# A change to a kernel

A Trainium2 kernel in raw Bass. Each change is traced through the code before it is run; then its result is given, and at the end why.

## The inputs

From the reference program:

~~~python
D_MODEL = 2048
BATCH = 1
SEQ = 256
DEPTH = 2
FFN_HIDDEN = ((8 * D_MODEL + 3 * 256 - 1) // (3 * 256)) * 256
SC_WIDTH = D_MODEL // 2
SC_KERNEL = 3
DN_HEADS = 8
DN_HEAD_DIM = 128
DN_WIDTH = DN_HEADS * DN_HEAD_DIM
DN_CONV = 4
DN_CHUNK = 64
HY_WIDTHS = [SC_WIDTH, SC_WIDTH, SC_WIDTH, 3 * DN_WIDTH, DN_WIDTH, DN_HEADS, DN_HEADS]
HY_COLS = sum(HY_WIDTHS)
NSA_HEADS = 16
NSA_KV_HEADS = 4
NSA_HEAD_DIM = 128
NSA_KV_WIDTH = NSA_KV_HEADS * NSA_HEAD_DIM
CMP_BLOCK = 32
CMP_STRIDE = 16
CMP_HIDDEN = 2 * NSA_HEAD_DIM
SEL_BLOCK = 64
N_SELECT = 16
WINDOW = 512
SEL_Q_BLOCK = 16
WIN_Q_BLOCK = 128
NSA_WIDTHS = [NSA_HEADS * NSA_HEAD_DIM] + [NSA_KV_WIDTH] * 6 + [3 * NSA_HEADS]
NSA_COLS = sum(NSA_WIDTHS)
ATTN_SCALE = NSA_HEAD_DIM ** -0.5
ROPE_THETA = 10000.0
LN_EPS = 1e-5
NORM_EPS = 1e-6
NEG_INF = -1e30
DEEPNORM_ALPHA = (2 * DEPTH) ** 0.25
DEEPNORM_BETA = (8 * DEPTH) ** -0.25
N_EVEN = (DEPTH + 1) // 2
N_ODD = DEPTH // 2
~~~

The reference program's inputs, by name, type and shape:

~~~text
x: float32 [1, 256, 2048]
positions: int32 [1, 256]
ln_mix_g: float32 [2, 2048]
ln_mix_b: float32 [2, 2048]
ln_ffn_g: float32 [2, 2048]
ln_ffn_b: float32 [2, 2048]
ffn_w_in: float32 [2, 2048, 11264]
ffn_w_out: float32 [2, 5632, 2048]
hy_w_in: float32 [1, 2048, 7184]
sc_conv_w: float32 [1, 3, 1024]
dn_conv_w: float32 [1, 4, 3072]
dn_a_log: float32 [1, 8]
dn_dt_bias: float32 [1, 8]
dn_norm_w: float32 [1, 128]
hy_w_out: float32 [1, 2048, 2048]
nsa_w_in: float32 [1, 2048, 5168]
cmp_pos_k: float32 [1, 32, 128]
cmp_w1_k: float32 [1, 4096, 256]
cmp_w2_k: float32 [1, 256, 128]
cmp_pos_v: float32 [1, 32, 128]
cmp_w1_v: float32 [1, 4096, 256]
cmp_w2_v: float32 [1, 256, 128]
nsa_w_out: float32 [1, 2048, 2048]
~~~

## The kernel

This version passes the check below. Parts that the changes do not touch are left out, as marked.

~~~python
from contextlib import ExitStack
import numpy as np
import concourse.bass as bass
from concourse import mybir
F32 = mybir.dt.float32
F32R = mybir.dt.float32r
I32 = mybir.dt.int32
ALU = mybir.AluOpType
ACT = mybir.ActivationFunctionType
AX = mybir.AxisListType
ds = bass.ds
P = 128
D = 2048
KT = D // P
SEQ = 256
NT = SEQ // P
# ... lines 17 to 23 left out
NH, NG = 16, 4
HPG = NH // NG
DH = 128
CMPB, STRIDE = 32, 16
NCMP = SEQ // STRIDE - CMPB // STRIDE + 1
# ... lines 29 to 33 left out
SCALE = DH ** -0.5
# ... lines 35 to 46 left out
        self.slab, self.chunk = {}, {}
# ... lines 48 to 56 left out
def trunk(nc, x_in, positions, ln_mix_g, ln_mix_b, ln_ffn_g, ln_ffn_b, ffn_w_in, ffn_w_out,
# ... lines 58 to 61 left out
    S, C = plan.slab, plan.chunk
    ctx = ExitStack()
    with ctx:
        def sem(name):
            return ctx.enter_context(nc.semaphore(name))
        place = [16512]
        def sb(name, shape, dt=F32, offset=None):
            size = 4 * int(np.prod(shape[1:]))
            if offset is None:
                offset = place[0]
                place[0] += (size + 31) // 32 * 32
            return nc.alloc_sbuf_tensor_at(name, shape, dt, offset=offset)
        raw = sb("raw", [P, RAW_SLOTS, 2048])
        w_hi = sb("w_hi", [P, HL_SLOTS, 1024], F32R)
        w_lo = sb("w_lo", [P, HL_SLOTS, 1024], F32R)
        xt_hi = sb("xt_hi", [P, KT, SEQ], F32R)
# ... lines 78 to 83 stand in the diff
        big = sb("big", [P, 12288])
        yt = sb("yt", [P, KT, SEQ])
        gb_at = place[0]
        gb = sb("gb", [P, 2, D])
# ... lines 88 to 100 left out
        sm = sb("sm", [P, 16, 16])
# ... lines 102 to 117 left out
        gb_flat = gb[:, :, :].rearrange("p a n -> p (a n)")
        def dn_tile(n):
            base, m = (gb_flat, n) if n < 8 else (vT_flat, n - 8)
# ... lines 121 to 136 left out
        qT = part(NH * SEQ, "p (h t) -> p h t", h=NH)
# ... lines 138 to 144 left out
        neg_cmp = part(NT * NCMP, "p (t n) -> p t n", t=NT)
        ok_cmp = part(NT * NCMP, "p (t n) -> p t n", t=NT)
# ... lines 147 to 153 left out
        cosb = yt_flat[:, 3072:3328].rearrange("p (t n) -> p t n", t=NT)
        sinb = yt_flat[:, 3328:3584].rearrange("p (t n) -> p t n", t=NT)
        cosc = yt_flat[:, 3584:3712]
        sinc = yt_flat[:, 3712:3840]
# ... lines 158 to 168 stand in the diff
        blk_at = (gb_at, big_at)
        blk_hi = [sb(f"blk_hi{b}", [P, blk_w], F32R, offset=blk_at[b]) for b in range(2)]
        blk_lo = [sb(f"blk_lo{b}", [P, blk_w], F32R, offset=blk_at[b] + 4 * D) for b in range(2)]
        spare_at = (big_at, big_at + 4 * 4096)
# ... lines 173 to 175 left out
        def pair(c):
            return bank[2 * (c % 2)], bank[2 * (c % 2) + 1]
        slab_in = [sem(f"slab_in{n}") for n in range(RAW_SLOTS)]
        w_hi_ready, w_lo_ready = sem("w_hi_ready"), sem("w_lo_ready")
        half_used = sem("half_used")
        a_hi_ready, a_lo_ready = sem("a_hi_ready"), sem("a_lo_ready")
        pair_free = [sem(f"pair_free{n}") for n in range(2)]
        sp_ready = [sem(f"sp_ready{n}") for n in range(4)]
        sp_free = [sem(f"sp_free{n}") for n in range(4)]
        x_in_sem, xt_in, small_in, nsa_in, w2_in = sem("x_in_sem"), [sem(f"xt_in{q}") for q in range(4)], sem("small_in"), sem("nsa_in"), sem("w2_in")
# ... lines 186 to 194 left out
        for_act, for_pe, from_act, gb_free = sem("for_act"), sem("for_pe"), sem("from_act"), sem("gb_free")
        block = ctx.enter_context(nc.Block())
        def pair(c):
            return bank[2 * (c % 2)], bank[2 * (c % 2) + 1]
        K, n_uses = {}, 0
        def uses(names):
            nonlocal n_uses
            for name in names:
                K[name] = n_uses
                n_uses += 1
# ... lines 205 to 216 left out
        for hh in range(2):
            uses([("ks", hh), ("qs", hh)])
        uses([("o", 0, hh) for hh in range(2)] + [("v", 1, hh) for hh in range(2)] + [("o", 1, hh) for hh in range(2)])
        uses([("y", t, hh) for t in range(NT) for hh in range(2)])
# ... lines 221 to 233 stand in the diff
            eng.wait_ge(sp_ready[K[name] % 4], at(K[name] // 4 + 1, i, per // 4))
# ... lines 235 to 241 stand in the diff
            return acc_bank(n, 1, q) if t else acc_bank(n, 0, (2, 3, 1, 2)[q])
        spared = {}
        for n, (name, kts) in enumerate(OUTER):
# ... lines 245 to 259 left out
        def wait_sp_read(eng, name):
            eng.wait_ge(sp_free[K[name] % 4], K[name] // 4 + 1)
# ... lines 262 to 266 left out
        FP, n_fp = {}, 0
        def hands(names):
            nonlocal n_fp
            for name in names:
                n_fp += 1
                FP[name] = n_fp
        hands([("g",)])
        hands([("rows", t, hh) for t, hh in units])
        for n in range(len(BLOCKS)):
# ... lines 276 to 281 stand in the diff
                if s >= RAW_SLOTS:
                    sp.wait_ge(w_lo_ready, at(2 * (s - RAW_SLOTS) + 2, i, 2 * per))
                sp.dma_start(view(raw[:, s % RAW_SLOTS, :]), src).then_inc(slab_in[s % RAW_SLOTS], 16)
# ... lines 285 to 292 left out
            def chunk(s, w, col, i=None, per=0):
                for quad in range(4):
                    slab(s + quad, cols(w, quad, col), as_in, i, per)
            def outer(name, w, n):
                with sp.Fori(0, n // 4) as i:
                    for j in range(4):
                        slab(S[name] + j, w[ds(i * 512 + j * P, P), :], lambda v: v, i, 4)
# ... lines 300 to 308 left out
            for quad in range(4):
                v = slice(4 * quad, 4 * quad + 4)
                sp.dma_start(yt[:, v, :], x_by_feature[:, v, :]).then_inc(xt_in[quad], 16)
# ... lines 312 to 316 left out
            small("ba", w)
            for j in range(2):
                for n, lo in enumerate((SC, 2 * SC, 0)):
# ... lines 320 to 336 stand in the diff
                chunk(S["vs"], w, slice(3072 + CH, 3072 + 2 * CH))
                for b, name in enumerate(("kc", "vc")):
                    chunk(S[name], w, slice(2048 + b * CH, 2048 + (b + 1) * CH))
                    if b == 0:
                        small("gates", w)
                for b, w1 in enumerate((cmp_w1_k, cmp_w1_v)):
                    for q in range(4):
                        slab(S["w1"] + 4 * b + q, w1[0][q * 1024:(q + 1) * 1024, :].rearrange("(l p) n -> p l n", p=P),
                             lambda v: v.rearrange("p (l n) -> p l n", l=8))
                for n, col in enumerate((0, 2, 3)):
# ... lines 347 to 353 stand in the diff
                sp.wait_ge(out_ready, n + 1)
                sp.dma_start(out[0, t * P:(t + 1) * P, col], x[:, t, col]).then_inc(out_done, 16)
            sp.wait_ge(out_done, 16 * len(pieces))
        @block.gpsimd
        def _(pool):
            def bcast(ap, n):
                return ap.rearrange("(a n) -> a n", a=1).to_broadcast([P, n])
            count = [0]
            def own(ins):
                count[0] += 1
                ins.then_inc(pool_chain, 1)
                pool.wait_ge(pool_chain, count[0])
            def select(ap, pattern, base, mult, fill):
                own(pool.affine_select(out=ap, in_=ap, pattern=pattern, compare_op=ALU.is_ge, fill=fill,
                                       base=base, channel_multiplier=mult))
            own(pool.memset(ident[:, :], 0.0))
            pool.affine_select(out=ident[:, :], in_=ident[:, :], pattern=[[-1, P]], compare_op=ALU.not_equal, fill=1.0,
                               base=0, channel_multiplier=1).then_inc(ident_ready, 1)
# ... lines 372 to 388 left out
            def layer_norm(n, g, b):
                pool.wait_ge(gb_free, n + 1)
# ... lines 391 to 424 left out
        def _(act):
            h_next = [0]
            def halves(count, i=None, per=0):
                for _ in range(count):
                    h = h_next[0]
                    if h >= 2 * total_slabs:
                        return
                    if h % 2 == 0:
                        act.wait_ge(slab_in[h // 2 % RAW_SLOTS], at(16 * (h // 2 // RAW_SLOTS + 1), i, 2 * per))
                    if slot_before(h) is not None:
                        act.wait_ge(half_used, at(slot_before(h) + 1, i, per))
                    act.activation(weights_of(h)[0], half_of(h), ACT.Copy).then_inc(w_hi_ready, 1)
                    h_next[0] += 1
# ... lines 438 to 440 left out
                h_next[0] += (n - 1) * per_halves
            def chunk_in(c, i=None, per=0):
                act.wait_ge(half_used, at(chunk_end[c], i, 16 * per))
                return pair(c)
            def early_split(name, kt):
                act.wait_ge(half_used, 2 * S[name])
                act.activation(xt_hi[:, kt, :], outer_src(name)[:, kt, :], ACT.Copy).then_inc(a_hi_ready, 1)
            def late_halves(name, n):
                for kt in range(EARLY[name]):
                    if kt < n - EARLY[name]:
                        early_split(name, EARLY[name] + kt)
                    halves(1)
                for kt in range(EARLY[name], n):
                    halves(2 if kt < n - 2 else n - 1 - kt)
            def outer(name, n, between=None):
                src = outer_src(name)
                def split(kt, i=None):
                    act.wait_ge(half_used, at(2 * (S[name] + kt) - 6, i, 8))
                    col = kt if i is None else ds(i * 4 + kt, 1)
# ... lines 460 to 474 left out
            def root(n, t):
                act.wait_ge(var_ready, NT * n + t + 1)
                act.activation(rstd[:, t:t + 1], mv[:, t, 1:2], ACT.Sqrt, bias=eps_ln[:, :]).then_inc(std_ready, 1)
            def normalise(n, t):
                act.wait_ge(nmr_ready, NT * n + t + 1)
                for c in range(2):
                    v = x[:, t, c * D // 2:(c + 1) * D // 2]
                    act.activation(v, v, ACT.Identity, bias=nmr[:, t:t + 1], scale=rstd[:, t:t + 1]).then_inc(x_normed, 1)
            def turned_hi(n, t, q):
                kts, tok = feature(t, q)
                if q % 2:
                    act.wait_ge(xT_ready, turn_no(n, t, q))
                    src = turned_bank(n, t, q)
                    for a in range(4):
                        kt = 4 * q + a
                        ins = act.activation(yt[:, kt, tok], src[:, a * P:(a + 1) * P], ACT.Identity,
                                             bias=lnT[:, 1, kt:kt + 1], scale=lnT[:, 0, kt:kt + 1])
# ... lines 492 to 515 left out
            def ffn(layer):
                c0, k0 = C[f"ffn{layer}"], K[("ffn", layer, 0)]
                n_sg = layer * (FFN // CH)
                def gate(c, n, i=None):
# ... lines 520 to 524 left out
                    ins.then_inc(pair_free[c % 2], 1)
                def put_hT(k, f, i=None):
                    for a in range(2):
                        act.wait_ge(sp_ready[(k + a) % 4], at((k + a) // 4 + 1, i, 1))
                        col = slice(f + 2 * a, f + 2 * a + 2) if i is None else ds(i * 8 + f + 2 * a, 2)
# ... lines 530 to 568 left out
            n_from = [0]
# ... lines 570 to 632 left out
            def z_out(j):
# ... lines 634 to 637 left out
                ins.then_inc(pair_free[c % 2], 1)
# ... lines 639 to 655 left out
            def squares(t, hh):
                n_ss = 11 + 2 * t + hh
                act.wait_ge(for_act, n_ss)
                _, AT, E, _, _, _ = tiles_of(t, hh)
# ... lines 660 to 662 left out
                act.wait_ge(from_act, n_from[0])
                done(act.activation(sm[:, 11, 4 * hh:4 * hh + 4], sm[:, 10, 4 * hh:4 * hh + 4], ACT.Sqrt,
                                    bias=eps_nm[:, :], scale=1.0 / DH))
# ... lines 666 to 690 left out
            def rotary_tables():
                act.wait_ge(for_act, 15)
# ... lines 693 to 699 left out
            def keep_values(n, c):
# ... lines 701 to 703 left out
                ins.then_inc(pair_free[c % 2], 1)
            halves(3)
            keep_values(0, C["vs"])
            for n, kv in enumerate(("kc", "vc")):
                if n:
                    halves(2)
                    c = C["gates"]
                    act.activation(gates_out, chunk_in(c)[0][:, 0:SEQ], ACT.Copy).then_inc(pair_free[c % 2], 1)
                halves(8)
                if n:
                    wait_sp(act, ("gates",))
                    act.activation(gates, last_cols(("gates",), 3 * NH), ACT.Sigmoid).then_inc(sp_free[K[("gates",)] % 4], 1)
# ... lines 716 to 719 left out
                ins.then_inc(pair_free[c % 2], 1)
                if n == 0:
                    rotary_tables()
            def put_hT(name):
                wait_sp(act, name)
                act.activation(cmp_hT[:, :, 0:NCG], sp_bank(name)[:, 0:128].rearrange("p (k n) -> p k n", k=2)[:, :, 0:NCG],
                               ACT.Copy).then_inc(sp_free[K[name] % 4], 1)
            for b in range(2):
# ... lines 728 to 730 left out
                    halves(5)
                else:
                    halves(8)
# ... lines 734 to 776 stand in the diff
                wait_sp(act, name)
                act.activation(pT_cmp[0:NCMP], sp_bank(name)[0:NCMP, :], ACT.Copy).then_inc(sp_free[K[name] % 4], 1)
                for b in range(2):
                    for k in range(t + 1):
                        name = ("pT", g, t, b, k)
                        wait_sp(act, name)
                        act.activation(pT_buf[b][:, k, :], sp_bank(name)[:, :], ACT.Copy).then_inc(sp_free[K[name] % 4], 1)
# ... lines 784 to 810 stand in the diff
            for t in range(NT):
                root(3, t)
        @block.vector
        def _(dv):
# ... lines 815 to 820 left out
            def to_act(ins):
                n_act[0] += 1
                ins.then_inc(for_act, 1)
# ... lines 824 to 827 left out
            def to_pe(ins, name):
                n_pe[0] += 1
                assert FP[name] == n_pe[0]
                ins.then_inc(for_pe, 1)
            def halves(count, i=None, per=0):
                for _ in range(count):
                    h = h_next[0]
                    if h >= 2 * total_slabs:
                        return
                    hi, lo = weights_of(h)
                    dv.wait_ge(w_hi_ready, at(h + 1, i, per))
                    dv.tensor_tensor(lo, half_of(h), hi.bitcast(F32), ALU.subtract).then_inc(w_lo_ready, 1)
                    h_next[0] += 1
# ... lines 841 to 850 left out
            def chunk_staged(c, i=None, per=0):
                dv.wait_ge(pair_free[c % 2], at(c // 2 + 1, i, per))
            def bc(ap, n):
                return ap.unsqueeze(1).to_broadcast([ap.shape[0], n, ap.shape[-1]])
            def over(ap, n):
                return ap.unsqueeze(2).to_broadcast([ap.shape[0], ap.shape[1], n])
            def early_split(name, kt):
                dv.wait_ge(a_hi_ready, A0[name] + kt + 1)
                dv.tensor_tensor(xt_lo[:, kt, :], outer_src(name)[:, kt, :], xt_hi[:, kt, :].bitcast(F32), ALU.subtract)\
                  .then_inc(a_lo_ready, 1)
            def late_halves(name, n):
                for kt in range(EARLY[name]):
                    if kt < n - EARLY[name]:
                        early_split(name, EARLY[name] + kt)
                    halves(1)
                for kt in range(EARLY[name], n):
                    halves(2 if kt < n - 2 else n - 1 - kt)
            def outer(name, n, between=None):
                src = outer_src(name)
                def split(kt, i=None):
                    dv.wait_ge(a_hi_ready, at(A0[name] + kt + 1, i, 4))
                    col = kt if i is None else ds(i * 4 + kt, 1)
# ... lines 873 to 887 left out
            def moments(n, t, c):
                if 4 * t + c < 7:
                    dv.wait_ge(bank_whole, 7 * n + 4 * t + c + 1)
                else:
                    dv.wait_ge(half_used, 2 * (S[("out0", "fout0", "out1", "fout1")[n]] + (FT if n % 2 else KT)))
# ... lines 893 to 1106 left out
            def sp_out(ins, name):
                ins.then_inc(sp_free[K[name] % 4], 1)
# ... lines 1109 to 1117 left out
            for t, hh in units:
                _, _, _, T, _, G = tiles_of(t, hh)
# ... lines 1120 to 1166 left out
            def values(t, hh):
                T = tiles_of(t, hh)[3]
                return dv.tensor_tensor(T, v_tok[:, t, 4 * hh:4 * hh + 4, :], over(beta[:, heads_of(t, hh)], DH), ALU.mult)
# ... lines 1170 to 1181 left out
            for hh in range(2):
                _, AT, _, T, _, _ = tiles_of(1, hh)
# ... lines 1184 to 1186 left out
                    ins = dv.scalar_tensor_tensor(T[:, h, :], sp4(("ks", hh))[:, h, :], nbe[:, n:n + 1], T[:, h, :], ALU.mult, ALU.add)
# ... lines 1188 to 1201 left out
            def gated(t, hh):
                AT = tiles_of(t, hh)[1]
# ... lines 1204 to 1213 left out
            for hh in range(2):
                name = ("o", 1, hh)
                AT = tiles_of(1, hh)[1]
# ... lines 1217 to 1226 left out
            mark().then_inc(gb_free, 1)
# ... lines 1228 to 1265 left out
            def block_lo(b):
                dv.tensor_tensor(blk_lo[b][:, 0:blk_n], yt_flat[:, 0:blk_n], blk_hi[b][:, 0:blk_n].bitcast(F32), ALU.subtract)\
                  .then_inc(for_pe, 1)
# ... lines 1269 to 1276 left out
            dv.wait_ge(from_act, 20)
# ... lines 1278 to 1298 left out
            dv.tensor_tensor(ra, ra, rb, ALU.add).then_inc(for_pe, 1)
            def rope(c):
                chunk_staged(c)
                for t in range(NT):
                    v = rope_in[:, t, :].rearrange("p (h d) -> p h d", h=4)
                    va = rope_a[:, t, :].rearrange("p (h d) -> p h d", h=4)
                    vb = rope_b[:, t, :].rearrange("p (h d) -> p h d", h=4)
                    dv.tensor_tensor(va, v, bc(cosb[:, t, :], 4), ALU.mult)
                    dv.tensor_tensor(vb[:, :, 0:hd], v[:, :, hd:DH], bc(sinb[:, t, 0:hd], 4), ALU.mult)
                    ins = dv.tensor_tensor(vb[:, :, hd:DH], v[:, :, 0:hd], bc(sinb[:, t, hd:DH], 4), ALU.mult)
                to_act(ins)
                dv.wait_ge(for_act, n_act[0])
                dv.tensor_tensor(rope_a, rope_a, rope_b, ALU.add).then_inc(for_pe, 1)
            def put_T(k, dst):
                for a in range(2):
                    dv.wait_ge(sp_ready[(k + a) % 4], (k + a) // 4 + 1)
                    dv.tensor_copy(dst(a), bank[4 + (k + a) % 4][:, :].rearrange("p (h t) -> p h t", h=2)).then_inc(sp_free[(k + a) % 4], 1)
            for b in range(2):
# ... lines 1317 to 1321 left out
                else:
                    put_T(K[("kv", 0, 0)], lambda a: ksT[:, 0, 2 * a:2 * a + 2, :])
                rope(C["kv"] + b)
# ... lines 1325 to 1346 stand in the diff
                        wait_sp(dv, name)
                        mask = neg_upper.rearrange("p a n -> p (a n)")[:, SEQ - kn:SEQ]
                        sp_out(dv.scalar_tensor_tensor(v[:, hp * k:hp * k + hp, :], sp_bank(name)[:, :].rearrange("p (h n) -> p h n", h=hp),
                                                       SCALE, bc(mask, hp), ALU.mult, ALU.add), name)
                    for k in range(t + 1):
# ... lines 1352 to 1369 stand in the diff
                        w = cf[:, 4 * b + h:4 * b + h + 1]
                        if b == 0:
                            ins = dv.tensor_scalar(o_buf[:, h, :], sp4(name)[:, h, :], w, None, ALU.mult)
                        else:
                            ins = dv.scalar_tensor_tensor(o_buf[:, h, :], sp4(name)[:, h, :], w, o_buf[:, h, :], ALU.mult, ALU.add)
                    sp_out(ins, name)
                    wait_sp_read(dv, name)
# ... lines 1377 to 1404 stand in the diff
        @block.tensor
        def _(pe):
            n_pe = [0]
# ... lines 1408 to 1412 left out
            def sp_done(ins, name):
                ins.then_inc(sp_ready[K[name] % 4], 1)
            def handed(name):
                pe.wait_ge(for_pe, FP[name])
# ... lines 1417 to 1422 left out
            def half_in_chunk(s, quad, hf, b, by_token, i=None, per=0):
# ... lines 1424 to 1446 left out
            def chunk(s, c, by_token, i=None, per=0, between=None, m=None, after=None):
                if c >= 2:
                    pe.wait_ge(pair_free[c % 2], at(c // 2, i, per // 2))
                b = pair(c)
                if between:
                    after = {2: between}
                for quad in range(4):
                    slab_in_chunk(s, quad, b, by_token, i, 4 * per, m, after)
            def small(s, c):
                if c >= 2:
                    pe.wait_ge(pair_free[c % 2], c // 2)
# ... lines 1458 to 1467 left out
            def small_T(name, c, src):
                pe.wait_ge(pair_free[c % 2], c // 2 + 1)
# ... lines 1470 to 1473 left out
            def outer(name, n, layer, last_hidden=None):
# ... lines 1475 to 1479 left out
                def pair_read(c_last):
                    pe.wait_ge(pair_free[c_last % 2], c_last // 2 + 1)
# ... lines 1482 to 1560 left out
            def late_outer(name, n, norm):
                for kt in range(EARLY[name], n - TAIL):
                    outer_tile(name, norm, kt, range(NT))
                outer_tail(name, norm, n)
# ... lines 1565 to 1633 left out
            for n in range(6):
                if n == 0:
                    after = {2: lambda: small_T("ba", C["ba"], ba_out)}
                elif n < 5:
                    after = {3: lambda: squares_sum(2 * n - 2), 6: lambda: squares_sum(2 * n - 1)}
                else:
                    after = {5: decays}
# ... lines 1641 to 1643 left out
            def transposes(name, srcs, rows=P):
                b = sp_use(name)
                for h, src in enumerate(srcs):
                    ins = pe.transpose(b[0:rows, h * P:(h + 1) * P], src, ident[:, :])
                sp_done(ins, name)
            n_z = [0]
            def z_halves(count):
                for _ in range(count):
                    j, m = divmod(n_z[0], 8)
                    c = C["z0"] + j
                    if m == 0:
                        pe.wait_ge(pair_free[c % 2], c // 2)
# ... lines 1656 to 1670 left out
            for t, hh in units:
                v = slice(t * P, (t + 1) * P)
                _, _, _, T, _, G = tiles_of(t, hh)
# ... lines 1674 to 1685 left out
            for n in range(1, len(BLOCKS)):
                for t, hh in units:
                    _, _, E, T, X, G = tiles_of(t, hh)
# ... lines 1689 to 1692 left out
                for t, hh in units:
                    _, _, E, T, X, G = tiles_of(t, hh)
# ... lines 1695 to 1698 left out
            n_out = [0]
            def out_halves(count, norm=0, name="out0"):
                for _ in range(count):
                    col, kt = divmod(n_out[0], EARLY[name])
                    h = 2 * S[name] + n_out[0]
                    pe.wait_ge(a_lo_ready, A0[name] + kt + 1)
                    pe.wait_ge(w_lo_ready, h + 1)
                    for cc in range(2):
                        w = [part_[:, cc * CH:(cc + 1) * CH] for part_ in weights_of(h)]
                        for t in range(NT):
                            v = slice(t * P, (t + 1) * P)
                            ins = passes(acc_bank(norm, t, 2 * col + cc)[:, :], xt_hi[:, kt, v], xt_lo[:, kt, v], *w, kt == 0, False)
                    used(ins)
                    n_out[0] += 1
            def corrected(t):
                for hh in range(2):
                    _, _, _, T, X, _ = tiles_of(t, hh)
# ... lines 1716 to 1727 left out
            for c in (C["z0"], C["z1"]):
                pe.wait_ge(pair_free[c % 2], c // 2 + 1)
            out_halves(1)
            for hh in range(2):
                G = tiles_of(0, hh)[5]
# ... lines 1733 to 1755 left out
            if stop == "l0":
                return
            head(1)
# ... lines 1759 to 1765 stand in the diff
                for k in range(2):
                    ins = pe.transpose(b[:, 64 * k:64 * k + NCG], cmp_h[0:NCG, k * P:(k + 1) * P], ident[0:NCG, 0:NCG])
                sp_done(ins, name)
# ... lines 1769 to 1776 left out
            def keys_cmp_T():
                nonlocal n_fpe
                n_fpe += 1
                pe.wait_ge(for_pe, n_fpe)
# ... lines 1781 to 1792 left out
            for b_ in range(2):
                c = C["w1"] + b_
                pe.wait_ge(pair_free[c % 2], c // 2)
                b = pair(c)[0]
                n_fpe += 1
                pe.wait_ge(for_pe, n_fpe)
# ... lines 1799 to 1811 left out
            def heads_T(names):
                for a, name in enumerate(names):
                    b = sp_use(name)
                    for h in range(2):
                        for t in range(NT):
                            ins = pe.transpose(b[:, h * SEQ + t * P:h * SEQ + (t + 1) * P],
                                               rope_a[:, t, (2 * a + h) * P:(2 * a + h + 1) * P], ident[:, :])
                    sp_done(ins, name)
            def turned(names):
                nonlocal n_fpe
                n_fpe += 1
                pe.wait_ge(for_pe, n_fpe)
                heads_T(names)
# ... lines 1825 to 1827 left out
            def second():
                if b_ == 0:
                    values_cmp()
                turned([("kv", b_, a) for a in range(2)])
            chunk(S["kv"], C["kv"], True, between=first)
# ... lines 1833 to 1839 stand in the diff
                    for a in range(2):
                        wait_sp_read(pe, ("q", 2 * g + a))
                name = ("c", g, t)
# ... lines 1843 to 1846 left out
                kn = (t + 1) * P
                hp = HPG // (t + 1)
                for br in range(2):
                    for k in range(t + 1):
                        name = ("s", g, t, br, k)
                        b = sp_use(name)
                        for h in range(hp):
# ... lines 1854 to 1870 stand in the diff
                b = sp_use(name)
                for h in range(HPG):
                    ins = pe.matmul(b[:, h * P:(h + 1) * P], pT_cmp[0:NCMP, h * P:(h + 1) * P], vcmp[0:NCMP, g, :], start=True, stop=True)
                sp_done(ins, name)
                for br in range(2):
                    name = ("po", g, t, br)
                    for k in range(t + 1):
                        wait_sp_read(pe, ("pT", g, t, br, k))
                    b = sp_use(name)
                    for h in range(HPG):
                        for k in range(t + 1):
                            ins = pe.matmul(b[:, h * P:(h + 1) * P], pT_buf[br][:, k, h * P:(h + 1) * P],
# ... lines 1883 to 1909 stand in the diff
        'nsa_w_in', 'cmp_pos_k', 'cmp_w1_k', 'cmp_w2_k', 'cmp_pos_v', 'cmp_w1_v', 'cmp_w2_v', 'nsa_w_out']
def kernel(**inputs):
    import concourse.bacc as bacc
# ... lines 1913 to 1939 left out
~~~

## The check

Each version is built for the chip and then run in the instruction-level simulator with its race detector on. The run must end, and the outputs must be finite and agree with the reference within bounds. A version can fail by a data race, a semaphore race, a deadlock, NaN or inf, wrong values, a read of memory that it has not written, or a refusal by the build. The simulator fills memory that was never written with NaN and refuses most reads of bytes that still belong to an earlier tile.

## Change 1, to the kernel above

~~~diff
--- before.py
+++ after.py
@@ -78,6 +78,7 @@
         xt_lo = sb("xt_lo", [P, KT, SEQ], F32R)
         x_at = place[0]
         x = sb("x", [P, NT, D])
+        a_at = place[0]
         a_hi = sb("a_hi", [P, 4, SEQ], F32R)
         a_lo = sb("a_lo", [P, 4, SEQ], F32R)
         big_at = place[0]
@@ -158,11 +159,12 @@
         blk_sum = yt_flat[:, 0:CMPB * NCG].rearrange("p (l r) -> p l r", l=CMPB)
         angle = yt_flat[:, 2048:2240].rearrange("p (a n) -> p a n", a=3)
         turns = yt_flat[:, 2240:2432].rearrange("p (a n) -> p a n", a=3)
-        sc_buf = [gb_flat[:, 1024 * n:1024 * n + 1024] for n in range(2)]
+        sc_more = sb("sc_more", [P, 2048], offset=a_at)
+        sc_buf = [[base[:, 1024 * n:1024 * n + 1024] for n in range(2)] for base in (gb_flat, sc_more)]
         pT_buf = [gb_flat[:, 2048 + 1024 * n:3072 + 1024 * n].rearrange("p (k m) -> p k m", k=2) for n in range(2)]
         kc_flat = kcT.rearrange("p b h t -> p (b h t)")
         o_buf = kc_flat[:, 0:512].rearrange("p (h d) -> p h d", h=HPG)
-        sc_cmp = kc_flat[:, 512:512 + HPG * NCMP].rearrange("p (h n) -> p h n", h=HPG)
+        sc_cmp = [kc_flat[:, 512 + 64 * t:512 + 64 * t + HPG * NCMP].rearrange("p (h n) -> p h n", h=HPG) for t in range(NT)]
         pT_cmp = kc_flat[:, 640:1152]
         gates = sm[:, 8:14, :].rearrange("p a b -> p (a b)").rearrange("p (t n) -> p t n", t=NT)
         blk_n, blk_w = CMPB * NCG, CMPB * NCG + P - NCG
@@ -221,13 +223,30 @@
         uses([("ffn", 0, n) for n in range(2 * FFN // CH)])
         uses([("gates",), ("kh",), ("kcmp",), ("kcmpT",), ("vh",), ("vcmp",)])
         uses([("kv", b, a) for b in range(2) for a in range(2)])
+        def scores_use(g, t):
+            uses([("c", g, t)] + [("s", g, t, b, k) for b in range(2) for k in range(t + 1)])
+        def probs_use(g, t):
+            uses([("cT", g, t)] + [("pT", g, t, b, k) for b in range(2) for k in range(t + 1)])
+        def outputs_use(g, t):
+            uses([("co", g, t)] + [("po", g, t, b) for b in range(2)])
+        uses([("q", a) for a in range(2)])
+        scores_use(0, 0)
         for g in range(NG):
-            uses([("q", 2 * g + a) for a in range(2)])
-            for t in range(NT):
-                uses([("c", g, t)] + [("s", g, t, b, k) for b in range(2) for k in range(t + 1)])
-                uses([("cT", g, t)] + [("pT", g, t, b, k) for b in range(2) for k in range(t + 1)])
-                uses([("co", g, t)] + [("po", g, t, b) for b in range(2)] + [("oT", g, t)])
+            scores_use(g, 1)
+            if g:
+                uses([("oT", g - 1, 1)])
+            probs_use(g, 0)
+            outputs_use(g, 0)
+            uses([("oT", g, 0)])
+            probs_use(g, 1)
+            if g < NG - 1:
+                uses([("q", 2 * g + 2 + a) for a in range(2)])
+                scores_use(g + 1, 0)
+            outputs_use(g, 1)
+        uses([("oT", NG - 1, 1)])
         uses([("ffn", 1, n) for n in range(2 * FFN // CH)])
+        def softmax_row(t, n):
+            return sm[:, (4 + n if t == 0 else 1 + n), :]
         def sp_bank(name):
             return bank[4 + K[name] % 4]
         def wait_sp(eng, name, i=None, per=0):
@@ -235,7 +254,7 @@
         HEAD = ("ffn0", "vs", "ffn1", "fout1")
         OUTER = (("out0", KT), ("fout0", FT), ("out1", KT), ("fout1", FT))
         TAIL = 3
-        EARLY = {"out0": KT // 2}
+        EARLY = {"out0": KT // 2, "out1": KT - HPG}
         def acc_bank(n, t, c):
             return pair(C[HEAD[n]] + t)[c] if c < 2 else bank[4 + 2 * t + c - 2]
         def turned_bank(n, t, q):
@@ -276,6 +295,23 @@
             hands([("m", t, n, hh) for t, hh in units])
         for name in ("rhs", "on"):
             hands([(name, t, hh) for t in range(NT) for hh in range(2)])
+        hands([("blocks", b) for b in range(2)] + [("keys",)] + [("rope", b) for b in ("ks", "kw", 0)] + [("probs", 0, 0)])
+        for g in range(NG):
+            hands([("heads", g, 0), ("probs", g, 1)] + [("rope", g + 1)] * (g < NG - 1) + [("heads", g, 1)]
+                  + [("probs", g + 1, 0)] * (g < NG - 1))
+        FA, n_fa = {("rope", 0): 18}, 18
+        def told(names):
+            nonlocal n_fa
+            for name in names:
+                n_fa += 1
+                FA[name] = n_fa
+        told([("scores", 0, 0, b) for b in range(3)])
+        for g in range(NG):
+            told([("scores", g, 1, b) for b in range(3)])
+            if g < NG - 1:
+                told([("rope", g + 1)] + [("scores", g + 1, 0, b) for b in range(3)])
+        def exps_done(g, t, b):
+            return 20 + 3 * (2 * g + t) + b + 1
         @block.sync
         def _(sp):
             def slab(s, src, view, i=None, per=0):
@@ -320,17 +356,19 @@
                     chunk(S["sc"] + 12 * j + 4 * n, w, slice(lo + j * CH, lo + (j + 1) * CH))
             for j in range(2):
                 chunk(S["z0"] + 4 * j, w, slice(6144 + j * CH, 6144 + (j + 1) * CH))
-            for col in range(2):
-                for k in range(0, EARLY["out0"], 2):
-                    slab(S["out0"] + (EARLY["out0"] * col + k) // 2,
-                         hy_w_out[0][k * P:(k + 2) * P, col * 1024:(col + 1) * 1024].rearrange("(k p) n -> p k n", p=P),
-                         lambda v: v.rearrange("p (k n) -> p k n", k=2))
-                    if col and k == 2:
-                        sp.wait_ge(gb_free, 1)
-                        for t in range(NT):
-                            sp.dma_start(x[:, t, :], x_in[0, t * P:(t + 1) * P, :]).then_inc(x_in_sem, 16)
-            for k in range(EARLY["out0"], KT):
-                slab(S["out0"] + k, hy_w_out[0][k * P:(k + 1) * P, :], lambda v: v)
+            def early_outer(name, w, x_after=None):
+                for col in range(2):
+                    for k in range(0, EARLY[name], 2):
+                        slab(S[name] + (EARLY[name] * col + k) // 2,
+                             w[k * P:(k + 2) * P, col * 1024:(col + 1) * 1024].rearrange("(k p) n -> p k n", p=P),
+                             lambda v: v.rearrange("p (k n) -> p k n", k=2))
+                        if col and k == x_after:
+                            sp.wait_ge(gb_free, 1)
+                            for t in range(NT):
+                                sp.dma_start(x[:, t, :], x_in[0, t * P:(t + 1) * P, :]).then_inc(x_in_sem, 16)
+                for k in range(EARLY[name], KT):
+                    slab(S[name] + k, w[k * P:(k + 1) * P, :], lambda v: v)
+            early_outer("out0", hy_w_out[0], 2)
             ffn("ffn0", 0)
             if stop != "l0":
                 w = nsa_w_in[0]
@@ -347,7 +385,7 @@
                     chunk(S["kv"] + 4 * n, w, slice(3072 + col * CH, 3072 + (col + 1) * CH))
                 for j in range(4):
                     chunk(S["q"] + 4 * j, w, slice(j * CH, (j + 1) * CH))
-                outer("out1", nsa_w_out[0], KT)
+                early_outer("out1", nsa_w_out[0])
                 ffn("ffn1", 1)
             pieces = [(0, slice(0, D // 2)), (0, slice(D // 2, D))] + [(1, slice(c * CH, (c + 1) * CH)) for c in range(4)]
             for n, (t, col) in enumerate(pieces):
@@ -734,43 +772,39 @@
                 c = C["w1"] + b
                 sums = chunk_in(c)[0][0:NCG, 0:CMPH]
                 act.activation(cmp_h[0:NCG], sums, ACT.Gelu_apprx_tanh).then_inc(pair_free[c % 2], 1)
-            n_for = [15]
-            def rope_stage(c):
+            def rope_stage(c, n_for):
                 b = chunk_in(c)
-                act.wait_ge(for_act, n_for[0])
+                act.wait_ge(for_act, n_for)
                 for t in range(NT):
                     ins = act.activation(rope_in[:, t, :], b[t][:, :], ACT.Copy)
                 ins.then_inc(pair_free[c % 2], 1)
-                n_for[0] += 1
             halves(3)
             wait_sp(act, ("kcmp",))
             put_hT(("vh",))
             halves(5)
-            rope_stage(C["kv"])
+            rope_stage(C["kv"], 15)
             halves(8)
             name = ("vcmp",)
             wait_sp(act, name)
             act.activation(vcmp[0:NCMP], sp_bank(name)[0:NCMP, :].rearrange("p (g d) -> p g d", g=NG), ACT.Copy)\
                .then_inc(sp_free[K[name] % 4], 1)
-            rope_stage(C["kv"] + 1)
+            rope_stage(C["kv"] + 1, 16)
             halves(8)
             keep_values(1, C["kv"] + 2)
-            def from_dve():
-                n_for[0] += 1
-                act.wait_ge(for_act, n_for[0])
             def exps(g, t):
                 kn = (t + 1) * P
-                from_dve()
+                nmax, sums = softmax_row(t, 0), softmax_row(t, 1)
+                act.wait_ge(for_act, FA[("scores", g, t, 0)])
                 for h in range(HPG):
-                    ins = act.activation(sc_cmp[:, h, :], sc_cmp[:, h, :], ACT.Exp, bias=sm[:, 4, h:h + 1],
-                                         accum_out=sm[:, 5, h:h + 1])
+                    ins = act.activation(sc_cmp[t][:, h, :], sc_cmp[t][:, h, :], ACT.Exp, bias=nmax[:, h:h + 1],
+                                         accum_out=sums[:, h:h + 1])
                 done(ins)
                 for b in range(2):
-                    from_dve()
-                    v = sc_buf[b][:, 0:HPG * kn].rearrange("p (h n) -> p h n", h=HPG)
+                    act.wait_ge(for_act, FA[("scores", g, t, 1 + b)])
+                    v = sc_buf[t][b][:, 0:HPG * kn].rearrange("p (h n) -> p h n", h=HPG)
                     for h in range(HPG):
-                        ins = act.activation(v[:, h, :], v[:, h, :], ACT.Exp, bias=sm[:, 4, 4 + 4 * b + h:5 + 4 * b + h],
-                                             accum_out=sm[:, 5, 4 + 4 * b + h:5 + 4 * b + h])
+                        ins = act.activation(v[:, h, :], v[:, h, :], ACT.Exp, bias=nmax[:, 4 + 4 * b + h:5 + 4 * b + h],
+                                             accum_out=sums[:, 4 + 4 * b + h:5 + 4 * b + h])
                     done(ins)
             def probs_T(g, t):
                 name = ("cT", g, t)
@@ -784,27 +818,38 @@
             def heads_out(g, t):
                 put(("oT", g, t), qT[:, 4 * g:4 * g + 4, t * P:(t + 1) * P])
             halves(8)
-            rope_stage(C["q"])
+            rope_stage(C["q"], 17)
+            halves(3)
+            exps(0, 0)
+            halves(1)
             for g in range(NG):
-                n = 1 if g < NG - 1 else 0
-                halves(n)
+                exps(g, 1)
+                halves(1)
                 if g:
                     heads_out(g - 1, 1)
-                halves(2 * n)
-                exps(g, 0)
-                halves(n)
                 probs_T(g, 0)
-                halves(2 * n)
+                halves(1)
+                if g == NG - 1:
+                    for kt in range(8, EARLY["out1"]):
+                        early_split("out1", kt)
+                halves(2)
+                if g < NG - 1:
+                    rope_stage(C["q"] + g + 1, FA[("rope", g)])
+                if g == NG - 2:
+                    for kt in range(4):
+                        early_split("out1", kt)
                 heads_out(g, 0)
-                exps(g, 1)
-                halves(n)
+                halves(1)
                 probs_T(g, 1)
-                halves(n)
-                if n:
-                    rope_stage(C["q"] + g + 1)
+                if g == NG - 2:
+                    for kt in range(4, 8):
+                        early_split("out1", kt)
+                halves(1)
+                if g < NG - 1:
+                    exps(g + 1, 0)
+                halves(2)
             heads_out(NG - 1, 1)
-            for t in range(NT):
-                wait_sp_read(act, ("oT", NG - 1, t))
+            late_halves("out1", KT)
             outer("out1", KT)
             ln(2)
             ffn(1)
@@ -1325,22 +1370,20 @@
             halves(8)
             put_T(K[("kv", 1, 0)], lambda a: ksT[:, 1, 2 * a:2 * a + 2, :])
             wait_sp_read(dv, ("gates",))
-            nmax, sums, cf = sm[:, 4, :], sm[:, 5, :], sm[:, 6, :]
             gate_v = gates.rearrange("p t (h b) -> p t h b", b=3)
             def before(g, t):
                 return (g, 0) if t else (g - 1, 1)
             def scores(g, t):
                 kn = (t + 1) * P
-                if g or t:
-                    wait_sp(dv, ("co", *before(g, t)))
+                nmax = softmax_row(t, 0)
                 name = ("c", g, t)
                 wait_sp(dv, name)
                 v = sp_bank(name)[:, 0:HPG * NCMP].rearrange("p (h n) -> p h n", h=HPG)
-                sp_out(dv.scalar_tensor_tensor(sc_cmp, v, SCALE, bc(neg_cmp[:, t, :], HPG), ALU.mult, ALU.add), name)
+                sp_out(dv.scalar_tensor_tensor(sc_cmp[t], v, SCALE, bc(neg_cmp[:, t, :], HPG), ALU.mult, ALU.add), name)
                 wait_sp_read(dv, name)
-                to_act(dv.tensor_reduce(nmax[:, 0:4], sc_cmp, AX.X, ALU.max, negate=True))
+                to_act(dv.tensor_reduce(nmax[:, 0:4], sc_cmp[t], AX.X, ALU.max, negate=True))
                 for b in range(2):
-                    v = sc_buf[b][:, 0:HPG * kn].rearrange("p (h n) -> p h n", h=HPG)
+                    v = sc_buf[t][b][:, 0:HPG * kn].rearrange("p (h n) -> p h n", h=HPG)
                     hp = HPG // (t + 1)
                     for k in range(t + 1):
                         name = ("s", g, t, b, k)
@@ -1352,18 +1395,18 @@
                         wait_sp_read(dv, ("s", g, t, b, k))
                     to_act(dv.tensor_reduce(nmax[:, 4 + 4 * b:8 + 4 * b], v, AX.X, ALU.max, negate=True))
             def masked(g, t):
-                n_from[0] += 1
-                dv.wait_ge(from_act, n_from[0])
-                dv.tensor_tensor(sc_cmp, sc_cmp, bc(ok_cmp[:, t, :], HPG), ALU.mult).then_inc(for_pe, 1)
+                dv.wait_ge(from_act, exps_done(g, t, 0))
+                dv.tensor_tensor(sc_cmp[t], sc_cmp[t], bc(ok_cmp[:, t, :], HPG), ALU.mult).then_inc(for_pe, 1)
             def weights(g, t):
-                n_from[0] += 2
-                dv.wait_ge(from_act, n_from[0])
+                sums, cf = softmax_row(t, 1), softmax_row(t, 2)
+                dv.wait_ge(from_act, exps_done(g, t, 2))
                 own(dv.reciprocal(cf[:, 0:12], sums[:, 0:12]))
                 own(dv.tensor_tensor(cf[:, 0:12].rearrange("p (b h) -> p b h", b=3), cf[:, 0:12].rearrange("p (b h) -> p b h", b=3),
                                      gate_v[:, t, 4 * g:4 * g + 4, :].rearrange("p h b -> p b h"), ALU.mult))
             def branches(g, t):
                 if g or t:
                     wait_sp(dv, ("oT", *before(g, t)))
+                cf = softmax_row(t, 2)
                 for b, name in enumerate((("co", g, t), ("po", g, t, 0), ("po", g, t, 1))):
                     wait_sp(dv, name)
                     for h in range(HPG):
@@ -1377,28 +1420,47 @@
                 mark().then_inc(for_pe, 1)
             halves(8)
             rope(C["q"])
+            def turned_q(g):
+                put_T(K[("q", 2 * g)], lambda a: qT[:, 4 * g + 2 * a:4 * g + 2 * a + 2, :])
+            halves(3)
+            turned_q(0)
+            scores(0, 0)
+            masked(0, 0)
+            weights(0, 0)
+            halves(1)
             for g in range(NG):
-                n = 1 if g < NG - 1 else 0
-                halves(n)
-                put_T(K[("q", 2 * g)], lambda a: qT[:, 4 * g + 2 * a:4 * g + 2 * a + 2, :])
-                halves(2 * n)
-                scores(g, 0)
-                masked(g, 0)
-                halves(n)
-                weights(g, 0)
-                halves(n)
+                scores(g, 1)
+                halves(2)
                 branches(g, 0)
-                halves(n)
-                scores(g, 1)
                 masked(g, 1)
-                halves(n)
                 weights(g, 1)
-                halves(n)
+                if g == NG - 1:
+                    for kt in range(8, EARLY["out1"]):
+                        early_split("out1", kt)
+                halves(2)
+                if g == NG - 2:
+                    for kt in range(2):
+                        early_split("out1", kt)
+                if g < NG - 1:
+                    rope(C["q"] + g + 1)
+                if g == NG - 2:
+                    for kt in range(2, 4):
+                        early_split("out1", kt)
+                halves(1)
+                if g == NG - 2:
+                    for kt in range(4, 8):
+                        early_split("out1", kt)
+                halves(1)
+                if g < NG - 1:
+                    turned_q(g + 1)
+                    scores(g + 1, 0)
                 branches(g, 1)
-                if n:
-                    rope(C["q"] + g + 1)
+                if g < NG - 1:
+                    masked(g + 1, 0)
+                    weights(g + 1, 0)
+                halves(2)
             mark().then_inc(gb_free, 1)
-            outer("out1", KT)
+            late_halves("out1", KT)
             ln(2)
             ffn(1)
             last_ln(3)
@@ -1759,7 +1821,7 @@
             chunk(S["kc"], C["kc"], False)
             small(S["gates"], C["gates"])
             chunk(S["vc"], C["vc"], False, between=lambda: small_T("gates", C["gates"], gates_out))
-            n_fpe = n_fp
+            n_fpe = FP[("blocks", 0)] - 1
             def hidden_T(name, c):
                 pe.wait_ge(pair_free[c % 2], c // 2 + 1)
                 b = sp_use(name)
@@ -1833,7 +1895,6 @@
             for b_ in range(2):
                 chunk(S["kv"] + 4 * b_ + 4, C["kv"] + b_ + 1, True, between=second)
             chunk(S["q"], C["q"], True)
-            n_fa = 20
             def scores(g, t):
                 v = slice(t * P, (t + 1) * P)
                 if t == 0:
@@ -1854,17 +1915,14 @@
                             ins = pe.matmul(b[:, h * kn:(h + 1) * kn], qT[:, 4 * g + hp * k + h, v], ksT[:, br, g, 0:kn], start=True, stop=True)
                         sp_done(ins, name)
             def probs_T(g, t):
-                nonlocal n_fpe, n_fa
                 kn = (t + 1) * P
-                n_fpe += 1
-                pe.wait_ge(for_pe, n_fpe)
-                transposes(("cT", g, t), [sc_cmp[:, h, :] for h in range(HPG)], NCMP)
+                handed(("probs", g, t))
+                transposes(("cT", g, t), [sc_cmp[t][:, h, :] for h in range(HPG)], NCMP)
                 for br in range(2):
-                    pe.wait_ge(from_act, n_fa + 2 + br)
+                    pe.wait_ge(from_act, exps_done(g, t, 1 + br))
                     for k in range(t + 1):
-                        p_ = sc_buf[br][:, 0:HPG * kn].rearrange("p (h n) -> p h n", h=HPG)
+                        p_ = sc_buf[t][br][:, 0:HPG * kn].rearrange("p (h n) -> p h n", h=HPG)
                         transposes(("pT", g, t, br, k), [p_[:, h, k * P:(k + 1) * P] for h in range(HPG)])
-                n_fa += 3
             def outputs(g, t):
                 name = ("co", g, t)
                 wait_sp_read(pe, ("cT", g, t))
@@ -1883,27 +1941,53 @@
                                             vs[:, br, k, g * DH:(g + 1) * DH], start=k == 0, stop=k == t)
                     sp_done(ins, name)
             def heads_out(g, t):
-                nonlocal n_fpe
-                n_fpe += 1
-                pe.wait_ge(for_pe, n_fpe)
+                handed(("heads", g, t))
                 transposes(("oT", g, t), [o_buf[:, h, :] for h in range(HPG)])
+            def queries(g):
+                handed(("rope", g))
+                heads_T([("q", 2 * g + a) for a in range(2)])
+            n_q = [8]
+            def fill(count):
+                for _ in range(count):
+                    if n_q[0] < 8 * NG:
+                        j, m = divmod(n_q[0], 8)
+                        c = C["q"] + j
+                        if m == 0:
+                            pe.wait_ge(pair_free[c % 2], c // 2)
+                        half_in_chunk(S["q"] + 4 * j, m // 2, m % 2, pair(c), True)
+                        n_q[0] += 1
+                    else:
+                        if n_out[0] == 0:
+                            for c in (C["q"] + NG - 2, C["q"] + NG - 1):
+                                pe.wait_ge(pair_free[c % 2], c // 2 + 1)
+                        out_halves(1, 2, "out1")
+            n_out[0] = 0
+            fill(4)
+            queries(0)
+            scores(0, 0)
             for g in range(NG):
-                def queries():
-                    if g:
-                        heads_out(g - 1, 1)
-                    turned([("q", 2 * g + a) for a in range(2)])
-                def next_tile():
-                    heads_out(g, 0)
-                    scores(g, 1)
-                stages = {1: queries, 3: lambda: scores(g, 0), 4: lambda: probs_T(g, 0), 5: lambda: outputs(g, 0),
-                          6: next_tile, 7: lambda: probs_T(g, 1), 8: lambda: outputs(g, 1)}
+                scores(g, 1)
+                if g:
+                    heads_out(g - 1, 1)
+                fill(1)
+                probs_T(g, 0)
+                fill(1)
+                outputs(g, 0)
+                fill(2)
+                heads_out(g, 0)
+                probs_T(g, 1)
+                fill(2)
                 if g < NG - 1:
-                    chunk(S["q"] + 4 * (g + 1), C["q"] + g + 1, True, after=stages)
-                else:
-                    for stage in stages.values():
-                        stage()
+                    queries(g + 1)
+                    scores(g + 1, 0)
+                outputs(g, 1)
+                fill(2 if g < NG - 1 else 1)
             heads_out(NG - 1, 1)
-            outer("out1", KT, 1)
+            fill(1)
+            for name in (("co", NG - 1, 1), ("po", NG - 1, 1, 0), ("po", NG - 1, 1, 1), ("oT", NG - 1, 1)):
+                wait_sp_read(pe, name)
+            out_halves(EARLY["out1"], 2, "out1")
+            late_outer("out1", KT, 2)
             ffn(1)
 _INS = ['x', 'positions', 'ln_mix_g', 'ln_mix_b', 'ln_ffn_g', 'ln_ffn_b', 'ffn_w_in', 'ffn_w_out',
         'hy_w_in', 'sc_conv_w', 'dn_conv_w', 'dn_a_log', 'dn_dt_bias', 'dn_norm_w', 'hy_w_out',
~~~

### Trace

1. Hunks in order.
- SBUF: `sc_more` at `a_at` (over `a_hi`/`a_lo`), `sc_buf` and `sc_cmp` per `t`.
- Names: `uses` reordered over the four `sp` banks; `softmax_row` rows of `sm`; `EARLY["out1"] = 12`; FP and FA counts; `exps_done`.
- SP queue: `early_outer` for `out0` and `out1`.
- ACT: `rope_stage` takes its count, exps and splits are reordered, the two `oT` waits go, `late_halves("out1", KT)` is added.
- DVE: order of scores/branches, early splits, `late_halves` in place of `outer`.
- PE: `fill`, `queries`, the new loop, `late_outer` in place of `outer`.

2. Space. `sc_more` is 2048 x 4 = 8192 bytes. `a_hi` and `a_lo` are 4 x 256 x 4 = 4096 bytes each, and adjacent, so it fits exactly. `sc_cmp[1]` covers 576 up to 576 + 4*15 = 636, below `pT_cmp` at 640. Softmax rows are 4, 5, 6 and 1, 2, 3; `gates` holds rows 8 to 13. No overlap in the printed lines.

3. Does the order of `uses` match PE? PE issues q(0), scores(0,0); then scores(g,1), oT(g-1,1), probs(g,0), outputs(g,0), oT(g,0), probs(g,1), q(g+1), scores(g+1,0), outputs(g,1). The list has the same order for g = 0, 1 and 3, where the q and scores entries drop out. It matches.

4. Handed counts. DVE signals in the loop: `branches(g,0)` gives heads(g,0), `masked(g,1)` gives probs(g,1), then rope(g+1), heads(g,1), probs(g+1,0). `hands` lists exactly these. For `for_act`: scores(0,0), then scores(g,1), rope(g+1), scores(g+1,0), as in `told`. For `from_act`: ACT issues exps (0,0), (0,1), (1,0) and so on, and `20 + 3 * (2 * g + t) + b + 1` gives 21 first and 24 for (0,1,0). These agree.

5. The removed `wait_sp(dv, ("co", *before(g, t)))`: can `scores` overwrite a score buffer that PE still transposes? Before scores(g+1,0), DVE ran `branches(g,0)`, which waits for ("co",g,0), issued by PE after probs_T(g,0). Before scores(g,1), DVE ran `branches(g-1,1)`. Double buffering by `t` makes both enough.

6. PE fill counts. Before the loop 4; per g below 3, 1 + 1 + 2 + 2 + 2 = 8. Chunk q1 ends at the `fill(2)` before heads_out(0,0), so rope(1) can follow. Chunk q3 ends at that place in g = 2. From there `out_halves` runs: 4 in g = 2, 7 in g = 3, and 1 after, which is 12. With EARLY 12, column 0 is finished and `out_halves(EARLY["out1"], 2, "out1")` does column 1. The slab index (12 * col + k) // 2 spans 0 to 11, and then 12 to 15. Consistent.

7. Do early splits overwrite `xt_hi` while q reads it? `act.wait_ge(half_used, 2 * S[name])` waits for every q half. In g = 2 that value is reached before PE needs heads_out(2,0), and ACT splits after `rope_stage(3)`; no cycle there. DVE follows `a_hi_ready`. PE's first out halves take kt 0 and 1; DVE splits those before `rope(3)`, and PE's fill precedes `queries(3)`. That order works.

8. Sources of the splits on ACT. kt 4 to 7 read group 1 of `qT`; oT(1,1) is put at the top of g = 2. By the time half_used reaches 2 * S["out1"], PE has passed `outputs(2,0)`, whose bank use should need the release of oT(1,1). For kt 12 to 15, ACT does heads_out(3,1) and then `late_halves`, whose first `early_split(12)` waits only on a `half_used` value long reached. The removed lines `wait_sp_read(act, ("oT", NG - 1, t))` were the explicit waits for that same-engine read of `qT`. The Trainium skill's PSUM page calls ScalarE's queue strict FIFO, while the VectorE page shows a ScalarE accumulator output read stale by the next op without a wait. So this is a possible race; whether `put` holds a wait of its own is in left-out lines. kt 8 to 11 after oT(2,1) raise the same question.

9. Now the ACT tail against the others. DVE has `late_halves("out1", KT)` then `ln(2)`; PE has `late_outer("out1", KT, 2)` then `ffn(1)`. ACT has `late_halves("out1", KT)`, then the kept `outer("out1", KT)`, then `ln(2)`. Is the kept call harmless? Its `split` waits for `half_used` and, by its counterpart on DVE, which waits on `a_hi_ready` at A0 + kt + 1, belongs to a second set of 16 splits. DVE no longer runs that counterpart.

10. Halves on ACT. `late_halves` with EARLY 12 issues 12 + 2 + 2 + 1 + 0 = 17. PE still has 12 + 4 * 2 = 20 to use at that point, so by the same 3-half taper ACT is at or just beyond the end of `out1`, by whatever lead it held (HL_SLOTS is left out). `outer` is the routine that formerly carried the weights of 16 slabs. Its lines between are left out, but its signature and `split(kt, i)` over groups of 4 show it as a full pass.

11. Follow it. Any `halves` in that pass now name `ffn1` slabs. Each waits `half_used >= slot_before(h) + 1`. Once the slots are full, that needs PE to use `ffn1` halves. PE's `ffn(1)` needs the normalised, transposed rows, and these need ACT's `normalise`, `x_normed` and `turned_hi` of `ln(2)`, which sit behind the blocked `outer` on ACT's queue. ACT waits for PE, and PE for ACT. Even without filling the slots, `h_next` and `a_hi_ready` would stand past the values that `ffn(1)` expects.

12. Weighing. Layout, use order, counts and PE's filling close. The leftover `outer("out1", KT)` on ACT, with no partner on DVE or PE, should stop the run on every schedule, as far as its printed parts show. The unordered `qT` read in step 8 is met slightly earlier but is less certain, since it rests on how same-engine order is judged and on an unseen `put`. The forecast is a hang, with a data race as the second candidate.

Verdict before the run: it deadlocks (chance of passing: 5 in 100).

### Result

The version failed with a data race.

~~~text
RaceCondition: Single-core race (core 0)
READ(big_57) without proper synchronization with prior op WRITE(big_57) which is Activation instruction #961, but this READ is only synchronized with Activation instructions through #947.
Prior Instruction I-2595 : ACT Activation wait:S[sp_ready1]>=61 out=[dt.float32@big_57_set+2176:[[12288, 128], [256, 4], [1, 128]]] in=[dt.float32@bank5_set:[[512, 128], [1, 512]], 0, 1, 0] func=ActivationFunctionType.Copy  update:S[sp_free1]++1
Current Instruction I-2606 : ACT Activation wait:S[half_used]>=508 out=[dt.float32r@xt_hi_52_set+2048:[[4096, 128], [1, 256]]] in=[dt.float32@big_57_set+2048:[[12288, 128], [1, 256]], 0, 1, 0] func=ActivationFunctionType.Copy  update:S[a_hi_ready]++1
~~~

## Trying a fix

Step 8 found this: `big_57_set+2176` is oT(2,1), and I-2606 is `early_split("out1", 8)`, waiting only for `half_used` 508. Supply `wait_sp_read` there and before late split 12. Steps 9 to 11 found the surplus ACT `outer("out1", KT)`; remove it as well.

~~~diff
--- before.py
+++ after.py
@@ -831,4 +831,5 @@
                 halves(1)
                 if g == NG - 1:
+                    wait_sp_read(act, ("oT", NG - 2, 1))
                     for kt in range(8, EARLY["out1"]):
                         early_split("out1", kt)
@@ -850,6 +851,6 @@
                 halves(2)
             heads_out(NG - 1, 1)
+            wait_sp_read(act, ("oT", NG - 1, 1))
             late_halves("out1", KT)
-            outer("out1", KT)
             ln(2)
             ffn(1)
~~~

The two waits count ACT's own releases, already issued, so they add no cycle, and DVE follows through `a_hi_ready`. The `t = 0` copies and groups 0 and 1 are ordered through PE's bank reuse. Without `outer`, ACT and DVE each issue 17 halves and 16 splits for `out1`. The remaining risk is a later fault in left-out normalisation, weight-slot or count code that the early race hid; a pass is likelier. Chance of passing: 77 in 100.

The patched version passed the check.

The run confirms the two waits and the removal of ACT's `outer("out1", KT)` together, not the removal alone; the patched version was not run on a chip. It cures the race and gives up only the overlap of splits 8 and 12 with the end of the copies before them. The forecast's "each issue 17 halves" "for `out1`" is false: `out1` has 32 halves, and 17 is what `late_halves` alone issues.

## Why change 1 failed

The rule is the message's: program order on one engine does not order a read after a write. The count `2 * S[name]` covers a copy only where PE's waits, such as those for bank reuse, put that copy before it. PE reaches the count at the `fill(2)` before `heads_out(2, 0)`, before it transposes oT(2,1).

The four uses after oT(2,1) are ("cT", 3, 0), the two ("pT", 3, 0, ...) and ("co", 3, 0). Only the last reuses its bank, and no ACT wait before kt 8 depends on it. Before the change, every `out1` split came after the copies of group 3.

Harm on a chip is unclear: the Trainium skill's VectorE page reports a stale ScalarE read in the next instruction, and other ACT instructions stand between these two.

The trace in hindsight. Step 8 reached the place but left it open, and step 12 ranked it below the hang as resting on "an unseen `put`". The count from step 6 settles it: q ends before oT(2,1) is transposed, so `half_used` at 508 comes too early. Printed ACT copies out of the `sp` banks only wait on `sp_ready` and increment `sp_free`, so `put` was not likely to hold a wait of its own. In the passing kernel the splits came after ACT waits that follow the reuse of oT(2,1)'s bank by ("s", 3, 0, 0, 0). The two removed lines named only group 3's copies, which kt 12 to 15 read. Step 8's reasoning for kt 4 to 7 holds, since ("co", 2, 0) reuses the bank of oT(1,1).

Steps 9 to 12 named a second fault, the kept `outer("out1", KT)`. The patched version lacks it, and no run reached it, so its hang was not shown. Step 12's "met slightly earlier" already ranked the race first in time.

To carry over. When reads of a buffer are moved ahead of the waits that ended its writes, find for each moved read a wait whose count the last write must precede; a progress count of another job is one only where the write must come before it, as for kt 4 to 7, and order on the same ScalarE queue is not one for this checker.
